# A change to a kernel

A Trainium2 kernel in raw Bass. Each change is traced through the code before it is run; then its result is given, and at the end why.

## The inputs

From the reference program:

~~~python
D_MODEL = 1024
BATCH = 1
SEQ = 1024
DEPTH = 1
DEC_BATCH = 8
DEC_SEQ = 4
PAST_LEN = 8192
PAGE_SIZE = 128
HEAD_DIM = 128
MIX_WIDTH = D_MODEL // 2
N_HEADS = MIX_WIDTH // HEAD_DIM
N_BRANCH = 3
CONV_W = 4
D_FF = 4 * D_MODEL
CHUNK = 64
EPS = 1e-6
_SPLIT_SIZES = [MIX_WIDTH] * 4 + [N_HEADS] * 2 \
    + [MIX_WIDTH] * 4 + [N_HEADS] * 2 \
    + [MIX_WIDTH] * 4 \
    + [D_MODEL] * N_BRANCH
IN_COLS = sum(_SPLIT_SIZES)
kernel_name = "hybrid_mlstm_gdn_hgrn2_decode_step"
_drawn_inputs = setup_inputs
def setup_inputs(seed: int = 0) -> dict:
    key = jax.random.key(seed)
    ks = iter(jax.random.split(key, 32))
    def nrm(shape, s):
        return jax.random.normal(next(ks), shape, jnp.float32) * s
    W, H, Dh, D = MIX_WIDTH, N_HEADS, HEAD_DIM, D_MODEL
    dt = jnp.exp(jax.random.uniform(next(ks), (DEPTH, H), jnp.float32, math.log(1e-3), math.log(1e-1)))
    inp = {}
    inp['x_prompt'] = nrm((BATCH, SEQ, D), 1.0)
    inp['x_sample'] = nrm((DEC_BATCH, DEC_SEQ, D), 1.0)
    inp['state_mlstm_C'] = nrm((DEPTH, DEC_BATCH, H, Dh, Dh), 0.3)
    inp['state_mlstm_n'] = nrm((DEPTH, DEC_BATCH, H, Dh), 0.3)
    inp['state_mlstm_m'] = nrm((DEPTH, DEC_BATCH, H), 1.0)
    inp['state_gdn_S'] = nrm((DEPTH, DEC_BATCH, H, Dh, Dh), 0.3)
    inp['state_gdn_conv'] = nrm((DEPTH, DEC_BATCH, CONV_W - 1, 3 * W), 1.0)
    inp['state_hgrn_S'] = nrm((DEPTH, DEC_BATCH, H, Dh, Dh), 0.5)
    inp['norm1_w'] = 1.0 + nrm((DEPTH, D), 0.1)
    inp['w_in'] = nrm((DEPTH, D, IN_COLS), D ** -0.5)
    inp['ml_i_bias'] = nrm((DEPTH, H), 0.1)
    inp['ml_f_bias'] = jnp.linspace(3.0, 6.0, H, dtype=jnp.float32) + nrm((DEPTH, H), 0.1)
    inp['ml_norm_w'] = 1.0 + nrm((DEPTH, W), 0.1)
    inp['gd_conv_w'] = nrm((DEPTH, CONV_W, 3 * W), 0.5)
    inp['gd_A_log'] = jnp.log(jax.random.uniform(next(ks), (DEPTH, H), jnp.float32, 1.0, 16.0))
    inp['gd_dt_bias'] = dt + jnp.log(-jnp.expm1(-dt))
    inp['gd_norm_w'] = 1.0 + nrm((DEPTH, Dh), 0.1)
    inp['hg_lb_logits'] = nrm((DEPTH, W), 0.5)
    inp['hg_norm_w'] = 1.0 + nrm((DEPTH, W), 0.1)
    inp['w_branch'] = nrm((DEPTH, N_BRANCH, W, D), W ** -0.5)
    inp['w_out'] = nrm((DEPTH, D, D), D ** -0.5)
    inp['norm2_w'] = 1.0 + nrm((DEPTH, D), 0.1)
    inp['w_up'] = nrm((DEPTH, D, D_FF), D ** -0.5)
    inp['w_down'] = nrm((DEPTH, D_FF, D), 0.5 * D_FF ** -0.5)
    inp['final_norm_w'] = 1.0 + nrm((D,), 0.1)
    return inp
def setup_inputs(seed=0):
    import zlib
    import numpy as np
    out = dict(_drawn_inputs(seed))
    spreads = {}
    factors = {}
    for name, (base, spread) in spreads.items():
        noise = np.random.default_rng([zlib.crc32(name.encode()), seed]).standard_normal(out[name].shape)
        drawn = base * np.exp(spread * noise) if base else spread * noise
        out[name] = __import__('jax').numpy.asarray(drawn.astype(out[name].dtype))
    for name, factor in factors.items():
        out[name] = (out[name] * factor).astype(out[name].dtype)
    return out
~~~

## The kernel

This version passes the check below. Parts that the changes do not touch are left out, as marked.

~~~python
import math
from contextlib import ExitStack
import numpy as np
import concourse.bass as bass
from concourse import mybir
ALU = mybir.AluOpType
ACT = mybir.ActivationFunctionType
F32 = mybir.dt.float32
F32R = mybir.dt.float32r
P = 128
D_MODEL = 1024
SEQ = 1024
DEC_BATCH = 8
DEC_SEQ = 4
NS = DEC_BATCH * DEC_SEQ
T = SEQ + NS
W_MIX = D_MODEL // 2
H = 4
HD = 128
CONV_W = 4
HALO = CONV_W - 1
D_FF = 4 * D_MODEL
EPS = 1e-6
KT = D_MODEL // P
CH = 128
NCH = SEQ // CH
TG = 3
GN = T // TG
NPIECE = 3
ROWS_TILE = 0
HG_TILE = 1
GD_TILE = HG_TILE + 16
ML_TILE = GD_TILE + 16
GATE_TILE = ML_TILE + 16
NPROJ = GATE_TILE + 24
# ... lines 36 to 38 left out
FB = 8
FT = D_FF // P // FB
CLAMP = -44.0
MASKED = -1e30
HALVES = [1, 2, 4, 8, 16, 32, 64]
ML, GD, HG = range(3)
ROW_U, ROW_ELW, ROW_EM, ROW_G, ROW_BETA, ROW_EG, ROW_BEG = range(7)
TOK_W, TOK_EWS, TOK_NG, TOK_BETA, TOK_KD = range(5)
PC_N1, PC_N2, PC_NF, PC_MLN, PC_GDN, PC_HGN, PC_LB, PC_CONV = 0, 8, 16, 24, 28, 29, 33, 37
PC_ALL = PC_CONV + CONV_W * 12
CC_ID, CC_ONE, CC_NEGP, CC_NEGS, CC_LEV, CC_SEGP, CC_SEGS, CC_IND = 0, 128, 256, 384, 416, 1312, 1824, 1952
CC_HGP = 1960
CC_HGS = CC_HGP + 7 * 256
CC_ALL = CC_HGS + 2 * 64
def lin(const, step, i):
    return i * step + const
class Steps:
    def __init__(self, sem, names, credit=0):
        self.sem, self.names, self.credit, self.at = sem, names, credit, 0
    def step(self, name):
        assert self.names[self.at % len(self.names)] == name, (name, self.names[self.at % len(self.names)])
        self.at += 1
        return self.sem, 1
    def after(self, name, n=0, ahead=0):
        return self.sem, lin(self.names.index(name) + 1 + self.credit + len(self.names) * ahead, len(self.names), n)
    def all_of(self, n):
        return self.sem, lin(self.credit, len(self.names), n)
class Tile:
    def __init__(self, base, step=0, i=0):
        self.base, self.stride, self.i = base, step, i
    def next(self, k=1):
        return Tile(self.base + k, self.stride, self.i)
    @property
    def slot(self):
        return self.base % 2
    def number(self, times=1, plus=0):
        return lin(self.base * times + plus, self.stride * times, self.i)
    def uses(self, plus=0):
        return lin(self.base // 2 + plus, self.stride // 2, self.i)
    def bank(self, g):
        return (TG * self.base + g) % 2
    def bank_uses(self, g, plus=0):
        return lin((TG * self.base + g) // 2 + plus, TG * self.stride // 2, self.i)
def build(nc, xT, w_proj, w_half, w_full, par, con, rowpar, segrow, m0, conv0, st_ml, st_mn, st_gd, st_hg,
          yT, p_C, p_n, p_m, p_S, p_conv, p_H, s_C, s_n, s_m, s_S, s_conv, s_H):
    proj = nc.dram_tensor("proj", (NPROJ, P, HALO + T), F32, kind="Internal").ap()
    rowd = nc.dram_tensor("rowd", (7, H, T), F32, kind="Internal").ap()
    yd = nc.dram_tensor("yd", (12, P, T), F32, kind="Internal").ap()
    with ExitStack() as ctx:
        def sb(name, shape, dt=F32):
            return ctx.enter_context(nc.sbuf_tensor(name, shape, dt))
        def sem(name):
            return ctx.enter_context(nc.semaphore(name))
# ... lines 92 to 95 left out
        cst = sb("cst", [P, CC_ALL])
        prm = sb("prm", [P, PC_ALL])
        tok = sb("tok", [P, 5, NCH + 1, H])
        tokc = sb("tokc", [P, 5, H])
# ... lines 100 to 103 left out
        def arena(stack, name, shape, dt=F32):
            arena_of[name] = stack.enter_context(nc.sbuf_tensor(name, shape, dt))
            return arena_of[name]
# ... lines 107 to 122 left out
        N4 = H * CH
# ... lines 124 to 144 left out
        with ExitStack() as a:
# ... lines 146 to 151 left out
            d_qk = arena(a, "d_qk", [P, 2 * N4])
            d_bc = arena(a, "d_bc", [P, 4 * N4])
            d_de = arena(a, "d_de", [P, N4])
            d_at = arena(a, "d_at", [P, N4])
            d_lt = arena(a, "d_lt", [P, N4])
            d_mt = arena(a, "d_mt", [P, 7 * N4])
            d_tt = arena(a, "d_tt", [P, N4])
            d_t = arena(a, "d_t", [P, N4])
            d_vb = arena(a, "d_vb", [P, N4])
            d_kd = arena(a, "d_kd", [P, N4])
            d_r = arena(a, "d_r", [P, N4])
            d_S = arena(a, "d_S", [P, N4])
            d_xs, d_vn = d_de, d_lt
            d_sc = d_Ss[:, :, :, :].rearrange("p b h v -> p (b h v)")
        with ExitStack() as a:
            m_Cs = arena(a, "m_Cs", [P, DEC_BATCH, H, HD])
            m_in = arena(a, "m_in", [P, 4 * N4])
            m_bc = arena(a, "m_bc", [P, 3 * N4])
            m_ks = arena(a, "m_ks", [P, N4])
            m_e = arena(a, "m_e", [P, N4])
            m_pt = arena(a, "m_pt", [P, N4])
            m_so = arena(a, "m_so", [P, N4])
            m_gw = arena(a, "m_gw", [P, N4])
            m_qw = arena(a, "m_qw", [P, N4])
            m_vt = arena(a, "m_vt", [P, N4])
# ... lines 177 to 196 left out
        D = [ctx.enter_context(nc.psum_tensor(f"D{i}", [P, 512], F32)) for i in range(2)]
        M = [ctx.enter_context(nc.psum_tensor(f"M{i}", [P, 512], F32)) for i in range(6)]
# ... lines 199 to 205 left out
        def steps(name, names, credit=0):
            return Steps(sem(name), names.split(), credit)
        def load_w(sp, t, src, kt=KT):
            if not (isinstance(t.i, int) and t.base < 2):
                sp.wait_ge(w_lo_made, t.number(plus=-1))
            sp.dma_start(w_raw[:, t.slot, 0:kt * P], src).then_inc(w_loaded[t.slot], 16)
        def load_f(sp, t, src, kt=KT):
            buf, loaded, _ = raw(t)
            sp.wait_ge(w_lo_made, t.number(plus=-2))
            sp.dma_start(buf[:, 0:kt * P], src).then_inc(loaded, 16)
        def raw(t):
            if t.base >= FFN0:
                s, use = (t.base - FFN0) % 3, (t.base - FFN0) // 3
                return e_3[:, s, 0:KT * P], f_loaded[s], lin(16 * (use + 1), 16 * t.stride // 3, t.i)
            return w_raw[:, t.slot, :], w_loaded[t.slot], lin(16 * (t.base // 2 + 1), 8 * t.stride, t.i)
        def make_hi(act, t, kt=KT):
            if not (isinstance(t.i, int) and t.base < 2):
                act.wait_ge(groups_done, t.number(TG, -TG))
            buf, loaded, value = raw(t)
            act.wait_ge(loaded, value)
            nc.scalar.activation(w_hi[t.slot][:, 0:kt, :], buf[:, 0:kt * P].rearrange("p (k m) -> p k m", m=P),
                                 ACT.Copy).then_inc(w_hi_made, 1)
        def make_lo(pool, t, kt=KT):
            pool.wait_ge(w_hi_made, t.number(plus=1))
            nc.gpsimd.tensor_tensor(w_lo[t.slot][:, 0:kt, :], raw(t)[0][:, 0:kt * P].rearrange("p (k m) -> p k m", m=P),
                                    w_hi[t.slot][:, 0:kt, :].bitcast(F32), ALU.subtract).then_inc(w_lo_made, 1)
# ... lines 232 to 249 left out
        def evac_proj(act, t, g):
            if g == 0 and not (isinstance(t.i, int) and t.base < 2):
                act.wait_ge(stage_stored[t.slot], lin(16 * (t.base // 2), 8 * t.stride, t.i))
            act.wait_ge(groups_done, t.number(TG, g + 1))
            nc.scalar.activation(stage[:, t.slot, g * GN:(g + 1) * GN], D[t.bank(g)][:, 0:GN],
                                 ACT.Copy).then_inc(bank_free[t.bank(g)], 1)
            if g == TG - 1:
                act.wait_ge(bank_free[t.bank(2)], t.bank_uses(2, 2))
                act.wait_ge(bank_free[t.bank(1)], t.bank_uses(1, 2))
                act.dma_start(proj[t.number(), :, HALO:HALO + T], stage[:, t.slot, :]).then_inc(stage_stored[t.slot], 16)
        def stored_all(eng, n_tiles):
            eng.wait_ge(stage_stored[0], 16 * ((n_tiles + 1) // 2))
            eng.wait_ge(stage_stored[1], 16 * (n_tiles // 2))
        class Filler:
            def __init__(self, kind, eng, tile, n_tiles, slots, last_kt=KT):
                self.last_kt, self.kind, self.eng, self.tile, self.n, self.at = last_kt, kind, eng, tile, n_tiles, 0
                self.weights = [1] * slots if isinstance(slots, int) else slots
                self.late, self.before = [], None
            def evacuate(self):
                for t, g, kt in self.late:
                    if g is None:
                        (make_hi if self.kind == "act" else make_lo)(self.eng, t, kt)
                    else:
                        evac_proj(self.eng, t, g)
                self.late = []
# ... lines 275 to 297 left out
            def done(self):
                self.evacuate()
                assert self.at == len(self.weights), (self.at, len(self.weights))
        STATE_STEPS = "vx0 vx1 s20a s20b vx2 s21a s21b vx3 s22a s22b s23a s23b"
        DECAY_STEPS = " s10 s11 s12 s13"
# ... lines 303 to 322 left out
        def pcols(tile, ntile, col, n):
            v = proj[tile:tile + ntile].rearrange("t p c -> p t c")
            return v[:, :, bass.ds(col, n)]
        def ycols(branch, col, n):
            return yd[4 * branch:4 * branch + 4].rearrange("t p c -> p t c")[:, :, bass.ds(col, n)]
        def next_chunk(n):
            return (None, 0) if n is None else (n, n * CH + CH)
        def prefetch(eng, prev, step):
            if prev is not None:
                eng.wait_ge(*step[0].after(step[1], prev))
        def after_chunks(eng, n, of, out=None):
            for s in of:
                eng.wait_ge(*s.all_of(n))
            if out is not None:
                eng.wait_ge(out, lin(16, 16, n))
# ... lines 338 to 344 left out
            def spread(h):
                n = DEC_BATCH * HD
                eng.tensor_tensor(vx[0:NS, h % 2 * n:(h % 2 + 1) * n].rearrange("p (b v) -> p b v", v=HD),
                                  vt[0:NS, h * HD:(h + 1) * HD].unsqueeze(1).to_broadcast([NS, DEC_BATCH, HD]),
                                  cst[0:NS, CC_IND:CC_IND + DEC_BATCH].unsqueeze(2).to_broadcast([NS, DEC_BATCH, HD]),
                                  ALU.mult).then_inc(*dve_.step(f"vx{h}"))
# ... lines 351 to 370 left out
        def hgrn_front(kind, eng, n, ahead, sample):
            N = NS if sample else CH
            C4 = H * N
            act_, dve_, pool_ = (hsf_act, hsf_dve, hsf_pool) if sample else (hf_act, hf_dve, hf_pool)
            def hn(x, o=0):
                return x[:, o:o + C4].rearrange("p (h n) -> p h n", n=N)
            def per_head(x):
                return x.unsqueeze(2).to_broadcast([P, H, N])
# ... lines 379 to 414 left out
        def hgrn(kind, eng, n, slot, sample, with_next=False):
            N = NS if sample else CH
            C4 = H * N
            halves = HALVES[:2] if sample else HALVES
            L = len(halves)
            HF = C4 // 2
            pe_, act_, dve_, pool_ = (hs_pe, hs_act, hs_dve, hs_pool) if sample else (hg_pe, hg_act, hg_dve, hg_pool)
            col0 = SEQ if sample else None if n is None else n * CH
            def hn(x, o=0):
                return x[:, o:o + C4].rearrange("p (h n) -> p h n", n=N)
            def blk(x, hf, o=0):
                return x[:, o:o + C4].rearrange("p (b c) -> p b c", c=2 * hf)
            def cb(x, hf, o):
                return x[:, o:o + HF].rearrange("p (b c) -> p b c", c=hf)
            def tk(x, h=None):
                v = x[0:N, :].rearrange("p (h n) -> p h n", n=HD)
                return v if h is None else v[:, h, :]
# ... lines 432 to 435 left out
            def front():
                if with_next:
                    hgrn_front(kind, eng, n, 1, False)
# ... lines 439 to 490 left out
            if kind == "dve":
# ... lines 492 to 533 left out
                eng.tensor_tensor(hn(g_y), hn(M[1]), g_rr[:, 0:N].unsqueeze(1).to_broadcast([P, H, N]),
                                  ALU.mult).then_inc(*dve_.step("y1"))
                eng.wait_ge(*dve_.after("y1", n))
                eng.wait_ge(*pool_.after("gw", n))
                eng.tensor_tensor(g_y[:, 0:C4], g_y[:, 0:C4], g_gw[:, 0:C4], ALU.mult).then_inc(*dve_.step("y2"))
                if sample:
                    sample_states(*states)
                slot()
            if kind == "pool":
# ... lines 543 to 561 left out
                eng.wait_ge(*act_.after("ed", n))
                eng.tensor_tensor(g_kd[:, 0:C4], g_k[:, 0:C4], g_e2[:, 1, 0:C4], ALU.mult).then_inc(*pool_.step("kd"))
                eng.tensor_tensor(hn(g_gw), hn(g_sl, C4), prm[:, PC_HGN:PC_HGN + H].unsqueeze(2).to_broadcast([P, H, N]),
                                  ALU.mult).then_inc(*pool_.step("gw"))
# ... lines 566 to 571 left out
            if kind == "pe":
# ... lines 573 to 597 left out
                eng.wait_ge(*dve_.after("at", n))
                eng.wait_ge(*pool_.after("kd", n))
                for h in range(H):
                    i = eng.transpose(M[0][0:N, h * HD:(h + 1) * HD], hn(g_kd)[:, h, :], ident)
# ... lines 602 to 638 left out
        def rows(kind, eng, slot):
            def ends(x):
                return x[:, CH - 1:SEQ:CH], x[:, SEQ + DEC_SEQ - 1:T:DEC_SEQ]
            def cut(x):
                return (x[:, 0:SEQ].rearrange("h (c n) -> h c n", n=CH), x[:, SEQ:T].rearrange("h (c n) -> h c n", n=DEC_SEQ))
            if kind == "sp":
                eng.dma_start(r_mp[:, NCH:2 * NCH], m0).then_inc(rw_in, 16)
                eng.dma_start(r_tok[:, TOK_KD, :], segrow).then_inc(seg_ld, 16)
                eng.dma_start(r_par[:, 0:4], rowpar).then_inc(rw_in, 16)
# ... lines 648 to 650 left out
            if kind == "dve":
                eng.wait_ge(rw_in, 48)
                def ts(name, out, in_, s1, s2, o0, o1=None):
                    a = (o0,) if o1 is None else (o0, o1)
                    eng.tensor_scalar(out, in_, s1, s2, *a).then_inc(*rw_dve.step(name))
                    eng.wait_ge(*rw_dve.after(name))
                def tt(name, out, a, b, op):
                    eng.tensor_tensor(out, a, b, op).then_inc(*rw_dve.step(name))
                    eng.wait_ge(*rw_dve.after(name))
                def mag(name, out, x):
                    eng.scalar_tensor_tensor(out, x, -1.0, x, ALU.mult, ALU.max).then_inc(*rw_dve.step(name))
                    eng.wait_ge(*rw_dve.after(name))
# ... lines 663 to 713 left out
            if kind == "act":
# ... lines 715 to 731 left out
                eng.activation(r_tok[:, TOK_EWS, :], r_tok[:, TOK_EWS, :], ACT.Exp).then_inc(*rw_act.step("ews"))
                eng.activation(r_tok[:, TOK_KD, :], r_tok[:, TOK_KD, :], ACT.Exp).then_inc(*rw_act.step("kd"))
                eng.activation(r_row[:, ROW_EG, :], r_row[:, ROW_G, :], ACT.Exp).then_inc(*rw_act.step("eg"))
                slot()
# ... lines 736 to 760 left out
                slot()
        def stored_rows(eng):
            eng.wait_ge(stage_stored[0], 16)
        gd_in, gd_rows, gd_out = sem("gd_in"), sem("gd_rows"), sem("gd_out")
        gx_in, gx_st = sem("gx_in"), sem("gx_st")
        inv0 = sem("inv0")
        d_vx = d_mt[:, 0:2 * DEC_BATCH * HD]
        gd_pe = steps("gd_pe", "nq kkqk vk ks tr " + " ".join(f"x{j} y{j}" for j in range(1, 7)) + " vn o su ss", credit=1)
        gf_act = steps("gf_act", "e l s sq")
        gf_dve = steps("gf_dve", "c0 c2 a1 a2 cl cs")
        gf_pool = steps("gf_pool", "c1 c3 a")
        gd_act = steps("gd_act", "lq lk rq rk de0 de1 de2 de3 tr " + " ".join(f"x{j}" for j in range(1, 7)) + " vn sq2 rl rr", credit=1)
        gd_dve = steps("gd_dve", "tc qn kn ga lt lb m0 vb kd qkd r " + " ".join(f"tm{j} tt{j}" for j in range(1, 6))
                       + " tt6 s1 s2 y1 y2", credit=1)
        gd_pool = steps("gd_pool", "kb qg zw " + " ".join(f"mt{j}" for j in range(1, 7)), credit=1)
        gx_pe = steps("gx_pe", "nq kkqk vk ks kst tr x1 y1 vn o ss " + " ".join(f"su{h}" for h in range(H)))
        gxf_act = steps("gxf_act", "e l s sq")
        gxf_dve = steps("gxf_dve", "sx1 sx2 sx3 c0 c2 a1 a2 cl cs")
        gxf_pool = steps("gxf_pool", "c1 c3 a")
        gx_act = steps("gx_act", "lq lk rq rk de0 de1 de2 de3 kst tr x1 vn sq2 rl rr")
        gx_dve = steps("gx_dve", "tc qn kn ga lt lb m0 vb kd qkd r tt1 y1 y2 "
                       + STATE_STEPS)
        gx_pool = steps("gx_pool", "kb qg zw mt1" + DECAY_STEPS)
        def gdn_front(kind, eng, n, ahead, part, sample):
            N = NS if sample else CH
            C4, C12, C16 = H * N, 12 * N, 16 * N
            act_, dve_, pool_ = (gxf_act, gxf_dve, gxf_pool) if sample else (gf_act, gf_dve, gf_pool)
            scratch = d_sc if ahead else d_mt
            tap2, tap3, squares = scratch[:, C12:2 * C12], scratch[:, 0:C12], d_mt if sample else d_sc
            def tap(j):
                if sample:
                    return d_sx[:, :, :, j:j + DEC_SEQ]
                return d_ch[:, :].rearrange("p (t c) -> p t c", c=CH + HALO)[:, :, j:j + CH]
            def conv(x):
                if sample:
                    return x[:, 0:C12].rearrange("p (t b c) -> p t b c", b=DEC_BATCH, c=DEC_SEQ)
                return x[:, 0:C12].rearrange("p (t c) -> p t c", c=CH)
            def weight(j):
                w = prm[:, PC_CONV + 12 * j:PC_CONV + 12 * (j + 1)].unsqueeze(2)
                return w.unsqueeze(3).to_broadcast([P, 12, DEC_BATCH, DEC_SEQ]) if sample else w.to_broadcast([P, 12, CH])
            loaded = (gx_in, 16 * 7) if sample else (gd_in, lin(32 + 32 * ahead, 32, n))
            if kind == "dve":
                if part == 0:
# ... lines 804 to 810 left out
                    if ahead:
                        eng.wait_ge(*gd_pe.after("vk", n))
                        eng.wait_ge(*gd_pool.after("zw", n))
                    eng.tensor_tensor(conv(d_cv), tap(0), weight(0), ALU.mult).then_inc(*dve_.step("c0"))
# ... lines 815 to 854 left out
        def gdn(kind, eng, n, slot, sample, with_next=False):
            N = NS if sample else CH
            C4 = H * N
            J = 2 if sample else 7
# ... lines 859 to 861 left out
            def hn(x, o=0):
                return x[:, o:o + C4].rearrange("p (h n) -> p h n", n=N)
            def sq(x, h=None, o=0):
                v = x[0:N, o:o + C4].rearrange("p (h n) -> p h n", n=N)
                return v if h is None else v[:, h, :]
            def half(x, j, side, h=None):
                x = x[0:N, 0:C4] if h is None else x[0:N, h * N:(h + 1) * N]
                return x.rearrange("p (g c) -> p g c", c=2 << j)[:, :, side << j:(side + 1) << j]
            def tk(x, h=None):
                v = x[0:N, :].rearrange("p (h n) -> p h n", n=HD)
                return v if h is None else v[:, h, :]
            af = gxf_act if sample else gf_act
            squares = d_mt if sample else d_sc
            states = (kind, eng, (gx_pe, gx_dve, gx_pool), "su", "o", d_Ss,
                      lambda h: d_bc[:, 2 * C4 + h * N + DEC_SEQ - 1:2 * C4 + (h + 1) * N:DEC_SEQ], d_vn, d_vx, d_kd, ((0, 1), (2, 3)))
            def front(part=0):
                if with_next:
                    gdn_front(kind, eng, n, 1, part, False)
            if kind == "sp":
                sm = gx_in if sample else gd_in
                if sample:
                    for s in (gd_pe, gd_act, gd_dve, gd_pool):
                        eng.wait_ge(*s.all_of(NCH))
                    eng.wait_ge(gd_out, 16 * (NCH + 1))
                    eng.dma_start(d_ch[:, 0:C12].rearrange("p (t c) -> p t c", c=N), pcols(GD_TILE, 12, col0 + HALO, N)).then_inc(sm, 16)
                    eng.dma_start(d_ch[:, C12:C12 + 12 * DEC_BATCH * HALO], conv0).then_inc(sm, 16)
# ... lines 888 to 897 left out
                for k, q in enumerate((ROW_G, ROW_BETA, ROW_EG, ROW_BEG)):
                    eng.dma_start(hn(d_bc, k * C4), rowd[q:q + 1][:, :, bass.ds(col0, N)].rearrange("a h t -> (a h) t").unsqueeze(0).to_broadcast([P, H, N])).then_inc(sm if sample else gd_rows, 16)
                if sample:
                    eng.dma_start(flat_bh(d_Ss), of_state(st_gd)).then_inc(gxs_ld, 16)
                return
            loaded = (gx_in, 16 * 7) if sample else None if n is None else (gd_in, lin(32, 32, n))
            if not sample:
                after_chunks(eng, n, {"pe": [act_], "act": [pe_], "dve": [pe_, act_, pool_], "pool": [pe_, dve_]}[kind])
            GBC, BBC, EGB, BEGB = (hn(d_bc, k * C4) for k in range(4))
            if kind == "dve":
                tok_at = tok[:, :, NCH, :] if sample else tok[:, :, bass.ds(n, 1), :].squeeze(2) if not isinstance(n, int) else tok[:, :, n, :]
                eng.tensor_scalar(tokc[0:N, :, :], tok_at[0:N], 0.0, None, ALU.add).then_inc(*dve_.step("tc"))
                slot()
                slot()
                eng.wait_ge(*act_.after("rk", n))
                eng.tensor_tensor(d_qk[:, 0:C4], d_cv[:, 0:C4], d_pb[:, 0:C4], ALU.mult).then_inc(*dve_.step("qn"))
                eng.tensor_tensor(d_qk[:, C4:2 * C4], d_cv[:, C4:2 * C4], d_pb[:, C4:2 * C4], ALU.mult).then_inc(*dve_.step("kn"))
                neg = cst[0:N, CC_NEGS:CC_NEGS + N] if sample else cst[:, CC_NEGP:CC_NEGP + N]
                if not sample:
                    eng.wait_ge(gd_rows, lin(64, 64, n))
                    eng.wait_ge(gd_out, lin(16, 16, n))
                eng.tensor_tensor(sq(d_de), GBC[0:N], neg.unsqueeze(1).to_broadcast([N, H, N]), ALU.add).then_inc(*dve_.step("ga"))
                slot()
                eng.wait_ge(*act_.after("de3", n))
                eng.wait_ge(*pe_.after("kkqk", n))
                eng.tensor_tensor(sq(d_lt), sq(M[2]), sq(d_de), ALU.mult).then_inc(*dve_.step("lt"))
                eng.wait_ge(*dve_.after("lt", n))
                eng.tensor_tensor(sq(d_lt), sq(d_lt), BBC[0:N], ALU.mult).then_inc(*dve_.step("lb"))
                eng.wait_ge(*dve_.after("lb", n))
                eng.tensor_tensor(sq(d_tt), sq(d_lt), cst[0:N, CC_LEV:CC_LEV + N].unsqueeze(1).to_broadcast([N, H, N]), ALU.mult).then_inc(*dve_.step("m0"))
                eng.wait_ge(*dve_.after("m0", n))
                eng.tensor_tensor(sq(d_tt), cst[0:N, CC_ID:CC_ID + N].unsqueeze(1).to_broadcast([N, H, N]), sq(d_tt),
                                  ALU.subtract).then_inc(inv0, 1)
                eng.wait_ge(*pe_.after("vk", n))
                eng.tensor_tensor(tk(d_vb), tk(M[4]), tokc[0:N, TOK_BETA, :].unsqueeze(2).to_broadcast([N, H, HD]), ALU.mult).then_inc(*dve_.step("vb"))
                eng.tensor_tensor(tk(d_kd), tk(M[5]), tokc[0:N, TOK_KD, :].unsqueeze(2).to_broadcast([N, H, HD]), ALU.mult).then_inc(*dve_.step("kd"))
                eng.tensor_tensor(sq(d_at), sq(M[3]), sq(d_de), ALU.mult).then_inc(*dve_.step("qkd"))
                slot()
                slot()
                eng.wait_ge(*pe_.after("kst" if sample else "ks", n))
                eng.wait_ge(*dve_.after("vb", n))
                eng.tensor_tensor(tk(d_r), tk(d_vb), tk(M[4]), ALU.subtract).then_inc(*dve_.step("r"))
                front(0)
                front(1)
                for j in range(1, J):
                    slot()
                    eng.wait_ge(*pe_.after(f"y{j}", n))
                    if j < J - 1:
                        eng.tensor_tensor(half(d_t, j, 0), half(d_t, j, 0), half(M[3], j, 0), ALU.subtract).then_inc(*dve_.step(f"tm{j}"))
                    eng.tensor_tensor(half(d_tt, j, 1), half(d_tt, j, 1), half(M[2], j, 1), ALU.subtract).then_inc(*dve_.step(f"tt{j}"))
                    if j in (1, 3):
                        front(2 if j == 1 else 3)
# ... lines 950 to 959 left out
                eng.wait_ge(*act_.after("rr", n))
                eng.tensor_tensor(d_xs[:, 0:C4], M[5][:, 0:C4], d_t[:, 0:C4], ALU.mult).then_inc(*dve_.step("y1"))
                eng.wait_ge(*dve_.after("y1", n))
                eng.tensor_tensor(d_xs[:, 0:C4], d_xs[:, 0:C4], d_pb[:, 2 * C4:3 * C4], ALU.mult).then_inc(*dve_.step("y2"))
                slot()
                if sample:
                    sample_states(*states)
                slot()
            if kind == "pool":
                slot()
                slot()
                eng.wait_ge(*dve_.after("kn", n))
                if not sample:
                    eng.wait_ge(gd_rows, lin(64, 64, n))
                eng.tensor_tensor(hn(d_pb, 0), hn(d_qk, C4), BEGB, ALU.mult).then_inc(*pool_.step("kb"))
                eng.tensor_tensor(hn(d_pb, C4), hn(d_qk, 0), EGB, ALU.mult).then_inc(*pool_.step("qg"))
                eng.tensor_tensor(d_pb[:, 2 * C4:3 * C4], d_cv[:, 3 * C4:4 * C4], prm[:, PC_GDN:PC_GDN + 1].to_broadcast([P, C4]),
                                  ALU.mult).then_inc(*pool_.step("zw"))
                slot()
                eng.wait_ge(*dve_.after("lb", n))
                for j in range(1, J):
                    eng.tensor_tensor(sq(d_mt, None, j * N4), sq(d_lt), cst[0:N, CC_LEV + j * P:CC_LEV + j * P + N].unsqueeze(1).to_broadcast([N, H, N]),
                                      ALU.mult).then_inc(*pool_.step(f"mt{j}"))
                slot()
                slot()
                front()
                for _ in range(2 * (J - 1) + 3):
                    slot()
                if sample:
                    sample_states(*states)
                slot()
            if kind == "act":
# ... lines 992 to 999 left out
                eng.activation(d_pb[:, C4:2 * C4], d_pb[:, C4:2 * C4], ACT.Exp, scale=-0.5).then_inc(*act_.step("rk"))
                eng.wait_ge(*dve_.after("ga", n))
                for h in range(H):
                    eng.activation(sq(d_de, h), sq(d_de, h), ACT.Exp, bias=tokc[0:N, TOK_NG, h:h + 1]).then_inc(*act_.step(f"de{h}"))
                slot()
                if sample:
                    eng.wait_ge(*pe_.after("ks"))
                    eng.activation(d_pa[:, 0:C4], M[0][:, 0:C4], ACT.Copy).then_inc(*act_.step("kst"))
                slot()
                eng.wait_ge(*pe_.after("tr", n))
                eng.activation(sq(d_t), sq(M[0]), ACT.Copy).then_inc(*act_.step("tr"))
                slot()
                eng.wait_ge(*dve_.after("qkd", n))
                for j in range(1, J):
                    eng.wait_ge(*pe_.after(f"x{j}", n))
                    eng.activation(sq(d_xs), sq(M[1]), ACT.Copy).then_inc(*act_.step(f"x{j}"))
                    if j >= 4:
                        front(j - 4)
                    slot()
                    slot()
                eng.wait_ge(*pe_.after("vn", n))
                eng.activation(d_vn[0:N, :], M[1][0:N, :], ACT.Copy).then_inc(*act_.step("vn"))
                front(3)
                slot()
                eng.wait_ge(*pe_.after("o", n))
                eng.activation(d_t[:, 0:C4], M[5][:, 0:C4], ACT.Square).then_inc(*act_.step("sq2"))
# ... lines 1026 to 1029 left out
                slot()
                eng.wait_ge(*dve_.after("y2", n))
                eng.dma_start(ycols(GD, col0, N), hn(d_xs)).then_inc(gx_st if sample else gd_out, 16)
                slot()
                slot()
            if kind == "pe":
# ... lines 1036 to 1040 left out
                slot()
                eng.wait_ge(*dve_.after("kn", n))
                for h in range(H):
                    for q in range(2):
                        i = eng.matmul(M[2 + q][0:N, h * N:(h + 1) * N], hn(d_qk, C4)[:, h, :], hn(d_qk, (1 - q) * C4)[:, h, :], start=True, stop=True)
                i.then_inc(*pe_.step("kkqk"))
                for h in range(H):
                    eng.transpose(M[4][0:N, h * HD:(h + 1) * HD], hn(d_cv, 2 * C4)[:, h, :], ident)
                    i = eng.transpose(M[5][0:N, h * HD:(h + 1) * HD], hn(d_qk, C4)[:, h, :], ident)
                i.then_inc(*pe_.step("vk"))
                slot()
                eng.wait_ge(*pool_.after("kb", n))
                if sample:
# ... lines 1054 to 1059 left out
                    eng.wait_ge(*act_.after("kst"))
                    eng.wait_ge(*dve_.after("vb"))
                    for h in range(H):
                        i = eng.transpose(M[4][0:N, h * HD:(h + 1) * HD], d_pa[:, h * N:(h + 1) * N], ident)
                    i.then_inc(*pe_.step("kst"))
                else:
                    eng.wait_ge(*dve_.after("vb", n))
                    for h in range(H):
                        i = eng.matmul(M[4][0:N, h * HD:(h + 1) * HD], d_pb[:, h * N:(h + 1) * N], d_S[:, h * HD:(h + 1) * HD], start=True, stop=True)
                    i.then_inc(*pe_.step("ks"))
                slot()
                eng.wait_ge(inv0, NCH + 1 if sample else lin(1, 1, n))
                for h in range(H):
                    i = eng.transpose(sq(M[0], h), sq(d_tt, h), ident[0:N, 0:N])
                i.then_inc(*pe_.step("tr"))
                slot()
                for j in range(1, J):
# ... lines 1077 to 1079 left out
                    else:
                        eng.wait_ge(*dve_.after(f"tm{j - 1}", n))
                    for h in range(H):
                        i = eng.matmul(sq(M[1], h), sq(d_mt, h, j * N4), sq(d_t, h), start=True, stop=True)
# ... lines 1084 to 1086 left out
                    if j > 1:
                        eng.wait_ge(*dve_.after(f"tt{j - 1}", n))
                    for h in range(H):
                        i = eng.matmul(half(M[2], j, 1, h), sq(d_xs, h), half(d_tt, j, 1, h), start=True, stop=True)
# ... lines 1091 to 1094 left out
                    slot()
                eng.wait_ge(*dve_.after(f"tt{J - 1}", n))
                eng.wait_ge(*dve_.after("r", n))
                for h in range(H):
# ... lines 1099 to 1137 left out
        def mlstm(kind, eng, n, slot, sample):
            N = NS if sample else CH
# ... lines 1140 to 1142 left out
            def hn(x, o=0):
                return x[:, o:o + C4].rearrange("p (h n) -> p h n", n=N)
            def sq(x, h=None):
                v = x[0:N, 0:C4].rearrange("p (h n) -> p h n", n=N)
                return v if h is None else v[:, h, :]
            def tk(x, h=None):
                v = x[0:N, :].rearrange("p (h n) -> p h n", n=HD)
                return v if h is None else v[:, h, :]
            if kind == "sp":
# ... lines 1152 to 1165 left out
                for k, q in enumerate((ROW_U, ROW_ELW, ROW_EM)):
                    eng.dma_start(hn(m_bc, k * C4), rowd[q:q + 1][:, :, bass.ds(col0, N)].rearrange("a h t -> (a h) t").unsqueeze(0).to_broadcast([P, H, N])).then_inc(sm, 16)
                if sample:
                    eng.wait_ge(states_out, 16 * 2)
# ... lines 1170 to 1177 left out
            UB, ELW, EM = (hn(m_bc, k * C4) for k in range(3))
            if kind == "dve":
# ... lines 1180 to 1183 left out
                tok_at = tok[:, :, NCH, :] if sample else tok[:, :, bass.ds(n, 1), :].squeeze(2)
                eng.tensor_scalar(tokc[0:N, :, :], tok_at[0:N], 0.0, None, ALU.add).then_inc(*dve_.step("tc"))
                neg = cst[0:N, CC_NEGS:CC_NEGS + N] if sample else cst[:, CC_NEGP:CC_NEGP + N]
                eng.tensor_tensor(sq(m_e), UB[0:N], neg.unsqueeze(1).to_broadcast([N, H, N]), ALU.add).then_inc(*dve_.step("ga"))
                eng.tensor_scalar(m_so[:, 0:C4], m_in[:, 3 * C4:4 * C4], CLAMP, None, ALU.max).then_inc(*dve_.step("cl"))
                eng.tensor_tensor(m_qw[:, 0:C4], m_in[:, 0:C4], m_bc[:, C4:2 * C4], ALU.mult).then_inc(*dve_.step("qw"))
                eng.wait_ge(*dve_.after("qw", n))
                if sample:
                    eng.wait_ge(mxs_ld, 32)
                    eng.tensor_tensor(m_qn[:, 0:C4].rearrange("p (h b c) -> p h b c", b=DEC_BATCH, c=DEC_SEQ),
                                      m_qw[:, 0:C4].rearrange("p (h b c) -> p h b c", b=DEC_BATCH, c=DEC_SEQ),
                                      m_Ns[:, :, :].rearrange("p b h -> p h b").unsqueeze(3).to_broadcast([P, H, DEC_BATCH, DEC_SEQ]),
                                      ALU.mult).then_inc(*dve_.step("qn"))
                else:
                    eng.tensor_tensor(hn(m_qn), hn(m_qw), m_N[:, :].unsqueeze(2).to_broadcast([P, H, N]), ALU.mult).then_inc(*dve_.step("qn"))
                slot()
                eng.wait_ge(*act_.after("e3", n))
# ... lines 1201 to 1205 left out
                eng.wait_ge(*pe_.after("kt", n))
                eng.tensor_tensor(tk(m_kt), tk(M[4]), tokc[0:N, TOK_EWS, :].unsqueeze(2).to_broadcast([N, H, HD]), ALU.mult).then_inc(*dve_.step("kt"))
                slot()
                eng.wait_ge(*pe_.after("den", n))
# ... lines 1210 to 1217 left out
                if not sample:
# ... lines 1219 to 1221 left out
                    eng.wait_ge(*dve_.after("n1", n))
                    eng.wait_ge(*pe_.after("kn", n))
                    eng.tensor_tensor(m_C[:, :], m_C[:, :], M[3][:, :], ALU.add).then_inc(*dve_.step("c2"))
                    eng.tensor_tensor(m_N[:, :], m_N[:, :], M[0][:, 0:H], ALU.add).then_inc(*dve_.step("n2"))
                slot()
                eng.wait_ge(*act_.after("rr", n))
                eng.tensor_tensor(m_y[:, 0:C4], m_h[:, 0:C4], m_sq[:, 0:C4], ALU.mult).then_inc(*dve_.step("y1"))
                eng.wait_ge(*dve_.after("y1", n))
                eng.wait_ge(*pool_.after("gw", n))
                eng.tensor_tensor(m_y[:, 0:C4], m_y[:, 0:C4], m_gw[:, 0:C4], ALU.mult).then_inc(*dve_.step("y2"))
                slot()
                if sample:
# ... lines 1234 to 1240 left out
            if kind == "pool":
                eng.wait_ge(*act_.after("s3", n))
                eng.tensor_tensor(hn(m_gw), hn(m_so), prm[:, PC_MLN:PC_MLN + H].unsqueeze(2).to_broadcast([P, H, N]), ALU.mult).then_inc(*pool_.step("gw"))
                for _ in range(5):
                    slot()
# ... lines 1246 to 1334 left out
        PIECES = [(g, k) for g in range(TG) for k in range(KT)]
# ... lines 1336 to 1340 left out
        def norm_sum(kind, eng, which, x, sqs, total, k, ready=None):
# ... lines 1342 to 1356 left out
            def cols(g):
                return slice(g * GN, (g + 1) * GN)
            def piece(i):
                return tmp[i % 2][:, cols(i // 2 % TG)]
# ... lines 1361 to 1374 left out
                def low(i):
                    g, k = PIECES[i]
                    eng.wait_ge(*act_.after(f"h{i}"))
                    eng.tensor_tensor(xn_lo[:, k, cols(g)], piece(i), xn_hi[:, k, cols(g)].bitcast(F32), ALU.subtract).then_inc(*dve_.step(f"l{i}"))
# ... lines 1379 to 1391 left out
        def normed(which, g):
            return nm_dve[which].after(f"l{(g + 1) * KT - 1}")
        ORDER = [HG, GD, ML]
        Y_AT = {HG: (y_hi[:, :, :], y_lo[:, :, :]), GD: (xn_hi[:, 0:4, :], xn_lo[:, 0:4, :]), ML: (y_hi[:, :, :], y_lo[:, :, :])}
# ... lines 1396 to 1430 left out
        def split_merged(kind, eng, d):
            if kind == "act":
                eng.wait_ge(groups_done, TG * (MERGE0 + 16))
                eng.wait_ge(merged, TG * (16 + d + 1))
                eng.activation(xn_hi[:, d, :], acc[:, d, :], ACT.Copy).then_inc(mg_hi, 1)
            if kind == "dve":
                eng.wait_ge(mg_hi, d + 1)
                eng.tensor_tensor(xn_lo[:, d, :], acc[:, d, :], xn_hi[:, d, :].bitcast(F32), ALU.subtract).then_inc(mg_lo, 1)
# ... lines 1439 to 1465 left out
        def merge_pair(kind, eng, j0, i=0, next_kt=4):
# ... lines 1467 to 1503 left out
        def read_out(eng, t, groups=range(TG)):
            for g in groups:
                eng.wait_ge(bank_free[t.bank(g)], t.bank_uses(g, 2))
# ... lines 1507 to 1586 left out
        def of_state(x):
            return x.rearrange("b h k v -> k (b h) v")
        def flat_bh(x):
            return x[:, :, :, :].rearrange("k b h v -> k (b h) v")
        GD0 = GD_TILE
        SEG_ROW, SEG_HG = 2, 7
        LOOP_HG, LOOP_GD, LOOP_ML = GD0, GD0 + 19, GD0 + 38
        ROW_SLOTS, GX_SLOTS, ML_SLOTS = 6, 11, 6
        HG_SLOTS = [1, 4, 3, 3, 3, 2, 1, 1]
        GD_SLOTS = [0, 8, 5, 0, 2] + [2] * 10 + [2, 1] + [2, 2, 1, 0]
# ... lines 1597 to 1646 left out
        def whole_gdn_front(kind, eng, sample, slot):
            parts = {"dve": [(0, 1), (2, 3), (), (), (4,)], "act": [(), (0,), (1,), (2,), (3,)], "pool": [(), (0,), (), (), ()], "pe": [()] * 5}[kind]
            for at, some in enumerate(parts):
                for part in some:
                    gdn_front(kind, eng, 0, 0, part, sample)
                if at < 4:
                    slot()
        fronts = {"hg": lambda kind, eng, sample, slot: hgrn_front(kind, eng, 0, 0, sample), "gd": whole_gdn_front, "ml": None}
        def clear_hg(eng):
            for s in (rw_pe, rw_act, rw_dve):
                eng.wait_ge(*s.all_of(1))
            eng.wait_ge(rw_out, 16)
            eng.wait_ge(rw_mo, 32)
            eng.memset(g_S[:, :], 0.0).then_inc(ready, 1)
            eng.memset(g_kl[:, :], 0.0).then_inc(ready, 1)
        def clear_gd(eng):
            eng.wait_ge(st_out, 16 * 1)
            for s in (hs_pe, hs_act, hs_dve, hs_pool):
                eng.wait_ge(*s.all_of(1))
            eng.wait_ge(hs_st, 16)
            eng.memset(d_S[:, :], 0.0).then_inc(ready, 1)
        def clear_ml(eng):
            eng.wait_ge(st_out, 16 * 3)
            for s in (gx_pe, gx_act, gx_dve, gx_pool):
                eng.wait_ge(*s.all_of(1))
            eng.wait_ge(gx_st, 16)
            eng.memset(m_C[:, :], 0.0).then_inc(ready, 1)
            eng.memset(m_N[:, :], 0.0).then_inc(ready, 1)
        clear = {"hg": clear_hg, "gd": clear_gd, "ml": clear_ml}
        BANKS_BEFORE_FFN = TG * FFN0
        ALL_GROUPS = TG * (FFN0 + FB * (FT + KT))
        def evacuated_all(eng, n_groups):
            eng.wait_ge(bank_free[0], (n_groups + 1) // 2 + 1)
            eng.wait_ge(bank_free[1], n_groups // 2 + 1)
        def mixer_loads(sp, name, mixer, first, slots, slots_e, slots_s, tiles_s, after_first, after_sample):
            mixer("sp", sp, None, lambda: None, False)
            after_first()
            with sp.Fori(0, NCH - 1) as n:
                load_w(sp, Tile(first + 2, 2, n), w_proj[lin(first + 2, 2, n)])
                mixer("sp", sp, n, lambda: load_w(sp, Tile(first + 3, 2, n), w_proj[lin(first + 3, 2, n)]), False)
            for s in range(2):
                load_w(sp, Tile(first + 2 * NCH + s), w_proj[first + 2 * NCH + s])
            mixer("sp", sp, 0, None, True)
            after_sample()
            for t in range(first + 2 * NCH + 2, first + 2 * NCH + 2 + tiles_s):
                load_w(sp, Tile(t), w_proj[t] if t < NPROJ else w_half[t - MERGE0], KT if t < NPROJ else 4)
# ... lines 1693 to 1718 left out
            def out(dst, src, done=st_out):
                sp.dma_start(dst, src).then_inc(done, 16)
            def heads(x):
                return x[:, :].rearrange("p (h v) -> p h v", v=HD)
            def out_p_H():
                sp.wait_ge(*hg_dve.all_of(NCH))
                out(p_H.rearrange("h k v -> k h v"), heads(g_S))
            def out_p_S():
                out(p_S.rearrange("h k v -> k h v"), heads(d_S))
                sp.wait_ge(*gxf_dve.after("sx3"))
                out(s_conv, d_ch[:, 12 * NS:12 * NS + 12 * DEC_BATCH * HALO])
            def out_p_C():
                out(p_conv, proj[GD_TILE:GD_TILE + 12, :, SEQ:SEQ + HALO])
                out(p_C.rearrange("h k v -> k h v"), heads(m_C))
                sp.wait_ge(n_out, 1)
                out(p_n, m_no[:, :])
# ... lines 1735 to 1761 left out
        def _(pool):
            pool.memset(halo0[:, :], 0.0).then_inc(ready, 1)
            make_lo(pool, Tile(0))
            mix_program("pool", pool)
            merge_all("pool", pool)
            for d in range(KT):
                out_proj("pool", pool, d)
            with pool.Fori(0, FB - 1) as i:
                ffn_block("pool", pool, i, False)
            ffn_block("pool", pool, FB - 1, True)
# ... lines 1772 to 1803 left out
            dve.tensor_tensor(lbt[:, 4, :], lbt[:, 3, :], lbt[:, 3, :], ALU.subtract).then_inc(*lb_dve.step("lb"))
# ... lines 1805 to 1821 left out
        def _(pe):
            pe.wait_ge(const_ld, 32)
            norm_scale("pe", pe, "1", xin, stage[:, 0, :], None, None, PC_N1)
            mix_program("pe", pe)
            merge_all("pe", pe)
            for d in range(KT):
                out_proj("pe", pe, d)
            norm_scale("pe", pe, "2", acc, e_c[:, :], None, None, PC_N2)
            with pe.Fori(0, FB - 1) as i:
                ffn_block("pe", pe, i, False)
            ffn_block("pe", pe, FB - 1, True)
            norm_scale("pe", pe, "3", acc, e_c[:, :], None, None, PC_NF)
def constants():
# ... lines 1835 to 1841 left out
    for j, hf in enumerate(HALVES):
        lev = (s // (2 * hf) == t // (2 * hf)) & (s % (2 * hf) < hf) & (t % (2 * hf) >= hf)
        c[:, CC_LEV + j * P:CC_LEV + (j + 1) * P] = lev
        for n, at, rows_ in ((CH, CC_HGP, P), (NS, CC_HGS, NS)):
# ... lines 1846 to 1849 left out
            c[:rows_, at + j * w:at + (j + 1) * w] = np.tile(part, (1, H))
# ... lines 1851 to 1855 left out
    return c, np.tile(row.astype(np.float32), (H, 1))
def tiles(w, k_tiles):
    n = w.shape[1] // P
    return w.reshape(k_tiles, P, n, P).transpose(2, 1, 0, 3).reshape(n, P, k_tiles * P)
def kernel(**inputs):
# ... lines 1861 to 1867 left out
    (ml_q, ml_k, ml_v, ml_o, ml_i, ml_f, gd_q, gd_k, gd_v, gd_z, gd_b, gd_a, hg_q, hg_f, hg_i, hg_g, ga, gb, gc) = (
        w[:, p:q] for p, q in zip(cuts[:-1], cuts[1:]))
# ... lines 1870 to 1878 left out
    def col(v):
        return v.reshape(-1, P).T
# ... lines 1881 to 1898 left out
    for k, v in ins.items():
        arrays[f"in_{k}"] = np.ascontiguousarray(v)
        aps[k] = nc.dram_tensor(f"in_{k}", v.shape, _mybir.dt.from_np(v.dtype), kind="ExternalInput").ap()
    for k, shape in outs.items():
        aps[k] = nc.dram_tensor(f"out_{k}", shape, F32, kind="ExternalOutput").ap()
# ... lines 1904 to 1919 left out
~~~

## The check

Each version is built for the chip and then run in the instruction-level simulator with its race detector on. The run must end, and the outputs must be finite and agree with the reference within bounds. A version can fail by a data race, a semaphore race, a deadlock, NaN or inf, wrong values, a read of memory that it has not written, or a refusal by the build. The simulator fills memory that was never written with NaN and refuses most reads of bytes that still belong to an earlier tile.

## Change 1, to the kernel above

~~~diff
--- before.py
+++ after.py
@@ -161,7 +161,7 @@
             d_kd = arena(a, "d_kd", [P, N4])
             d_r = arena(a, "d_r", [P, N4])
             d_S = arena(a, "d_S", [P, N4])
-            d_xs, d_vn = d_de, d_lt
+            d_vn = d_lt
             d_sc = d_Ss[:, :, :, :].rearrange("p b h v -> p (b h v)")
         with ExitStack() as a:
             m_Cs = arena(a, "m_Cs", [P, DEC_BATCH, H, HD])
@@ -770,7 +770,7 @@
         gf_dve = steps("gf_dve", "c0 c2 a1 a2 cl cs")
         gf_pool = steps("gf_pool", "c1 c3 a")
         gd_act = steps("gd_act", "lq lk rq rk de0 de1 de2 de3 tr " + " ".join(f"x{j}" for j in range(1, 7)) + " vn sq2 rl rr", credit=1)
-        gd_dve = steps("gd_dve", "tc qn kn ga lt lb m0 vb kd qkd r " + " ".join(f"tm{j} tt{j}" for j in range(1, 6))
+        gd_dve = steps("gd_dve", "tc ga qn kn db lt m0 vb kd qkd r " + " ".join(f"tm{j} tt{j}" for j in range(1, 6))
                        + " tt6 s1 s2 y1 y2", credit=1)
         gd_pool = steps("gd_pool", "kb qg zw " + " ".join(f"mt{j}" for j in range(1, 7)), credit=1)
         gx_pe = steps("gx_pe", "nq kkqk vk ks kst tr x1 y1 vn o ss " + " ".join(f"su{h}" for h in range(H)))
@@ -778,7 +778,7 @@
         gxf_dve = steps("gxf_dve", "sx1 sx2 sx3 c0 c2 a1 a2 cl cs")
         gxf_pool = steps("gxf_pool", "c1 c3 a")
         gx_act = steps("gx_act", "lq lk rq rk de0 de1 de2 de3 kst tr x1 vn sq2 rl rr")
-        gx_dve = steps("gx_dve", "tc qn kn ga lt lb m0 vb kd qkd r tt1 y1 y2 "
+        gx_dve = steps("gx_dve", "tc ga qn kn db lt m0 vb kd qkd r tt1 y1 y2 "
                        + STATE_STEPS)
         gx_pool = steps("gx_pool", "kb qg zw mt1" + DECAY_STEPS)
         def gdn_front(kind, eng, n, ahead, part, sample):
@@ -872,6 +872,8 @@
                 return v if h is None else v[:, h, :]
             af = gxf_act if sample else gf_act
             squares = d_mt if sample else d_sc
+            d_xs = d_de if sample else d_mt[:, 0:N4]
+            d_db = d_r
             states = (kind, eng, (gx_pe, gx_dve, gx_pool), "su", "o", d_Ss,
                       lambda h: d_bc[:, 2 * C4 + h * N + DEC_SEQ - 1:2 * C4 + (h + 1) * N:DEC_SEQ], d_vn, d_vx, d_kd, ((0, 1), (2, 3)))
             def front(part=0):
@@ -907,29 +909,28 @@
             if kind == "dve":
                 tok_at = tok[:, :, NCH, :] if sample else tok[:, :, bass.ds(n, 1), :].squeeze(2) if not isinstance(n, int) else tok[:, :, n, :]
                 eng.tensor_scalar(tokc[0:N, :, :], tok_at[0:N], 0.0, None, ALU.add).then_inc(*dve_.step("tc"))
+                neg = cst[0:N, CC_NEGS:CC_NEGS + N] if sample else cst[:, CC_NEGP:CC_NEGP + N]
+                if not sample:
+                    eng.wait_ge(gd_rows, lin(64, 64, n))
+                eng.tensor_tensor(sq(d_de), GBC[0:N], neg.unsqueeze(1).to_broadcast([N, H, N]), ALU.add).then_inc(*dve_.step("ga"))
                 slot()
                 slot()
                 eng.wait_ge(*act_.after("rk", n))
                 eng.tensor_tensor(d_qk[:, 0:C4], d_cv[:, 0:C4], d_pb[:, 0:C4], ALU.mult).then_inc(*dve_.step("qn"))
                 eng.tensor_tensor(d_qk[:, C4:2 * C4], d_cv[:, C4:2 * C4], d_pb[:, C4:2 * C4], ALU.mult).then_inc(*dve_.step("kn"))
-                neg = cst[0:N, CC_NEGS:CC_NEGS + N] if sample else cst[:, CC_NEGP:CC_NEGP + N]
-                if not sample:
-                    eng.wait_ge(gd_rows, lin(64, 64, n))
-                    eng.wait_ge(gd_out, lin(16, 16, n))
-                eng.tensor_tensor(sq(d_de), GBC[0:N], neg.unsqueeze(1).to_broadcast([N, H, N]), ALU.add).then_inc(*dve_.step("ga"))
                 slot()
                 eng.wait_ge(*act_.after("de3", n))
+                eng.tensor_tensor(sq(d_db), sq(d_de), BBC[0:N], ALU.mult).then_inc(*dve_.step("db"))
+                eng.wait_ge(*dve_.after("db", n))
                 eng.wait_ge(*pe_.after("kkqk", n))
-                eng.tensor_tensor(sq(d_lt), sq(M[2]), sq(d_de), ALU.mult).then_inc(*dve_.step("lt"))
+                eng.tensor_tensor(sq(d_lt), sq(M[2]), sq(d_db), ALU.mult).then_inc(*dve_.step("lt"))
                 eng.wait_ge(*dve_.after("lt", n))
-                eng.tensor_tensor(sq(d_lt), sq(d_lt), BBC[0:N], ALU.mult).then_inc(*dve_.step("lb"))
-                eng.wait_ge(*dve_.after("lb", n))
                 eng.tensor_tensor(sq(d_tt), sq(d_lt), cst[0:N, CC_LEV:CC_LEV + N].unsqueeze(1).to_broadcast([N, H, N]), ALU.mult).then_inc(*dve_.step("m0"))
+                eng.wait_ge(*pe_.after("vk", n))
+                eng.tensor_tensor(tk(d_vb), tk(M[4]), tokc[0:N, TOK_BETA, :].unsqueeze(2).to_broadcast([N, H, HD]), ALU.mult).then_inc(*dve_.step("vb"))
                 eng.wait_ge(*dve_.after("m0", n))
                 eng.tensor_tensor(sq(d_tt), cst[0:N, CC_ID:CC_ID + N].unsqueeze(1).to_broadcast([N, H, N]), sq(d_tt),
                                   ALU.subtract).then_inc(inv0, 1)
-                eng.wait_ge(*pe_.after("vk", n))
-                eng.tensor_tensor(tk(d_vb), tk(M[4]), tokc[0:N, TOK_BETA, :].unsqueeze(2).to_broadcast([N, H, HD]), ALU.mult).then_inc(*dve_.step("vb"))
                 eng.tensor_tensor(tk(d_kd), tk(M[5]), tokc[0:N, TOK_KD, :].unsqueeze(2).to_broadcast([N, H, HD]), ALU.mult).then_inc(*dve_.step("kd"))
                 eng.tensor_tensor(sq(d_at), sq(M[3]), sq(d_de), ALU.mult).then_inc(*dve_.step("qkd"))
                 slot()
@@ -976,7 +977,7 @@
                 eng.tensor_tensor(d_pb[:, 2 * C4:3 * C4], d_cv[:, 3 * C4:4 * C4], prm[:, PC_GDN:PC_GDN + 1].to_broadcast([P, C4]),
                                   ALU.mult).then_inc(*pool_.step("zw"))
                 slot()
-                eng.wait_ge(*dve_.after("lb", n))
+                eng.wait_ge(inv0, NCH + 1 if sample else lin(1, 1, n))
                 for j in range(1, J):
                     eng.tensor_tensor(sq(d_mt, None, j * N4), sq(d_lt), cst[0:N, CC_LEV + j * P:CC_LEV + j * P + N].unsqueeze(1).to_broadcast([N, H, N]),
                                       ALU.mult).then_inc(*pool_.step(f"mt{j}"))
@@ -1010,6 +1011,8 @@
                 eng.activation(sq(d_t), sq(M[0]), ACT.Copy).then_inc(*act_.step("tr"))
                 slot()
                 eng.wait_ge(*dve_.after("qkd", n))
+                if not sample:
+                    eng.wait_ge(gd_out, lin(16, 16, n))
                 for j in range(1, J):
                     eng.wait_ge(*pe_.after(f"x{j}", n))
                     eng.activation(sq(d_xs), sq(M[1]), ACT.Copy).then_inc(*act_.step(f"x{j}"))
~~~

### Trace

1. Hunks in order.
 - Arena: the alias `d_xs = d_de` goes; `d_vn = d_lt` stays.
 - `gd_dve` and `gx_dve`: `ga` moves behind `tc`, `lb` goes, and `db` enters before `lt`. Each list keeps its length.
 - In `gdn`: `d_xs` is `d_de` for the sample and `d_mt[:, 0:N4]` for prompt chunks; `d_db = d_r`.
 - DVE: `ga` and the `gd_rows` wait move ahead of two slots; the `gd_out` wait leaves; `db` is added; `lt` multiplies by `d_db`; `vb` moves before the `inv0` instruction.
 - Pool: the wait on `lb` becomes a wait on `inv0`.
 - Act: a prompt-only `gd_out` wait is placed before the `x{j}` copies.

2. Step names against issue order. DVE issues tc, ga, qn, kn, db, lt, m0, vb, (`inv0`, own semaphore), kd, qkd, r. The list reads "tc ga qn kn db lt m0 vb kd qkd r", so each `step` assertion holds in both variants. The prompt cycle still has 11 + 10 + 5 = 26 names, so with credit 1 `all_of(n)` remains 26n + 1. No printed wait names `lb` of these two objects after the diff.

3. Does the early `ga` overwrite a live `d_de`? For chunk 1, DVE begins with `after_chunks` on `[pe_, act_, pool_]`, so every chunk 0 step on those engines is complete. The chunk 0 readers were Act's exponentials, DVE's `db` and `qkd`, and no longer PE, because PE's `sq(d_xs, h)` is in `d_mt`. Act's `x1` of chunk 0 waited on `qkd`, so Act's completed cycle places both DVE reads in the past. The output DMA reads `hn(d_xs)`, now `d_mt`, so `ga` has no need of `gd_out`. Chunks 4 and 7 follow the same form.

4. Are the inputs of `ga` present? Prompt chunk n waits for `gd_rows` at 64 + 64n: 64, 320 and 512 for n = 0, 4, 7. Four row DMAs at 16 each make up one chunk. The sample has no wait beside `ga`. Its rows increment `gx_in`, and the sample front's `loaded` is `(gx_in, 16 * 7)`, covering all seven transfers. The DVE line of gdn_front that waits is left out; the printed definition is shared by the same front that precedes this `ga` on the DVE queue and feeds `rk`. Nothing printed shows an unready row there.

5. Can the earlier `gd_rows` wait close a cycle? SP loads the rows of chunk n + 1 inside `mixer("sp", sp, n, ...)`, and `prefetch` names steps of `prev`, that is n. Its interleaved `load_w` for tile first+3+2n needs the low part of tile first+1+2n. `make_hi` for that tile needs only tile first+2n−1 finished, which is before chunk n's second tile. Hence the row load does not require chunk n + 1 to advance on DVE. The exact prefetch names are left out.

6. Act's wait on `ga` used to imply `qn` and `kn` complete; now it implies only `tc` and `ga`. Does Act overwrite their operands in the gap? It next writes `d_de`, then, for the sample, `d_pa`, then `d_t`. `qn` and `kn` read `d_cv` and `d_pb`. The prompt front that rewrites later state runs on Act only after the `qkd` wait. Their `d_pb` inputs are overwritten by Pool only after `after("kn")`. The bias `tokc` comes from `tc`, counted before `ga`. This gap is harmless.

7. `db` writes `d_r` as `sq`, partitions 0:128 and 512 columns, or partitions 0:32 and 128 columns for the sample. The prior chunk's matmul reading `d_r` is covered by PE in `after_chunks`. `lt` reads it after `eng.wait_ge(*dve_.after("db", n))`, and that wait matters: the Trainium skill's VectorE page says DRAIN does not make a same-engine read after a write safe. `r` overwrites `d_r` only after the wait on `lt`. Operands are fp32; `lt` has one PSUM input, M[2]. All starts are partition 0. The product becomes (de·beta)·kk instead of (kk·de)·beta: rounding only, with masked terms still zero.

8. `vb` now precedes the `inv0` instruction and waits for PE `vk`. PE issues `kkqk` and `vk` with no slot or wait between them, and DVE already needed `kkqk`. Thus Pool waiting on `inv0` acquires no circular need: `vk` does not use `mt1`. PE's later `ks` waits on `vb`, count index 8, and may write M[4] while DVE reads M[5] for `kd`; those are different banks. `m0` is still waited for before `d_tt` is read back.

9. Pool's replacement: `inv0` is incremented once per chunk by DVE alone, so n = 0 wants 1, n = 7 wants 8 and the sample wants NCH + 1 = 9. The instruction carrying it is issued after the waits on `lt` and `m0`, so `d_lt` has landed. Act later overwrites the same bytes through `d_vn` after PE `vn`. The PE mask waits are partly left out, but PE needs the masks for its x steps, after Pool read `d_lt`. The new Pool wait gives the masks no weaker guarantee than `lb`.

10. Does the new prompt `d_xs` collide in `d_mt`? Pool writes offsets j*N4 for j = 1..6: columns 512 to 3583 of 3584. Columns 0:512 are untouched by masks. In chunk 0 the non-ahead front uses `d_mt` for `tap2` and `tap3`; those uses precede `qkd`, on which Act waits before `x1`. From chunk 0 onward, the ahead fronts use `scratch = d_sc`, and prompt squares use `d_sc` too. The first mask is not stored in `d_mt`: `m0` goes to `d_tt`.

11. DMA reuse: chunk n − 1's output reads `d_xs` and increments `gd_out`. Act waits for 16 + 16n before writing `x1`: 32 at n = 1, 128 at n = 7. The initial 16 is supplied by left-out code; the removed DVE wait used the identical value. DVE's `y1` follows Act `rr`, later in Act's queue than that wait, so both writers are ordered behind the DMA. The prior DMA cannot depend on the present `x1`, hence no hang. Only one `gd_out` transfer is in flight.

12. Transition to the sample: its front scratch and `d_vx` both cover `d_mt[:, 0:N4]`, which the last prompt DMA now reads. SP waits `gd_out` at 16*(NCH+1) = 144 before starting any `gx_in` load, and the front's inputs need those loads. The sample's own `d_xs` remains `d_de`, so sample `d_vx` writes do not meet its output in `d_mt`. The individual front waits are left out, but the printed load chain supplies the order.

13. View check: `d_mt[:, 0:N4]` is an fp32 view sliced by `x[0:N, 0:C4]`, the same width and partitions as the old tile. No allocation is added. Act copying PSUM into it, PE reading it as the stationary operand, DVE multiplying into it and the DMA read are legal SBUF uses.

14. Weighing: no conflict or missing count follows from the printed lines. The riskiest new access is Act's prompt `x1` write into `d_mt[:, 0:N4]` against the previous output DMA, closed by `eng.wait_ge(gd_out, lin(16, 16, n))`. Residual uncertainty is in the left-out prefetch and front lines. The forecast is a pass.

Verdict before the run: it passes the check (chance of passing: 88 in 100).

### Result

The version passed the check. It also gave the right result on a Trainium2 chip.

## Why change 1 passed

A near version failed with a data race:

~~~text
PsumBankConflict: PSUM bank conflict (core 0): PE WRITE(M3) and the earlier DVE READ(M3) both use PSUM bank 5, partitions 0-31, and nothing orders them: the earlier instruction is DVE instruction #435 and engine PE is only synchronized with DVE instructions through #433.
Prior Instruction I-3565 : DVE TensorTensor out=[dt.float32@d_at_set:[[512, 128], [1, 512]]] in=[dt.float32@M3_set:[[512, 128], [1, 512]], dt.float32@d_de_set:[[512, 128], [1, 512]]] op=AluOpType.mult  update:S[gd_dve]++1
[cut]
~~~

From that version to this one:

~~~diff
--- before.py
+++ after.py
@@ -1011,7 +1011,6 @@
                 eng.activation(sq(d_t), sq(M[0]), ACT.Copy).then_inc(*act_.step("tr"))
                 slot()
-                if sample:
-                    eng.wait_ge(*dve_.after("qkd"))
-                else:
+                eng.wait_ge(*dve_.after("qkd", n))
+                if not sample:
                     eng.wait_ge(gd_out, lin(16, 16, n))
                 for j in range(1, J):
~~~

The easiest place to break was the Act queue just before the `x{j}` copies, where the change puts a prompt-only `gd_out` wait beside `eng.wait_ge(*dve_.after("qkd", n))`. The two waits guard different memory. `gd_out` keeps `x1` off `d_mt[:, 0:N4]` while the previous output DMA reads it. `qkd` is the DVE read of `sq(M[3])`. DVE later reads `half(M[3], j, 0)` for `tm{j}`, so PE refills M[3] in the inverse steps, and PE takes its input `d_xs` from Act.

In the near version a prompt chunk had only the `gd_out` wait. The message names PE WRITE(M3) against DVE instruction #435, the multiply of M3 by `d_de` into `d_at`, which is `qkd`. PE was ordered with DVE only through #433, likely the subtract that increments `inv0`, with `kd` between them. The restored wait orders `qkd` before `x1`. The left-out PE lines likely carry PE's wait on that copy, which orders the M[3] write.

The deciding rule is in the message: one bank, common partitions, nothing ordering the two. The Trainium skill's PSUM page agrees: a TensorE write and a VectorE read of one bank and quadrant at once collide. The near version on a chip: not run.

The trace in hindsight. The forecast was right. Step 11 decided most of it by following `gd_out` to the `x1` write, and step 10 used the `qkd` wait to order the front's use of `d_mt`. The trace has a gap: it never asks what frees M[3] after `qkd`, the hazard the near run hit, and step 8 compares only M[4] with M[5]. Steps 4, 5, 9 and 12 leaned on left-out front, prefetch or PE wait lines. For this run, the pass settles those ordering doubts in the simulator, and the chip run gave the right result.

To carry over. When a wait is added or exchanged for a new buffer alias, list every memory the neighbouring wait protects through other engines, including a PSUM bank that a third engine refills after the signalled copy.
